# A change to a kernel

A Trainium2 kernel in raw Bass. Each change is traced through the code before it is run; then its result is given, and at the end why.

## The inputs

From the reference program:

~~~python
D_MODEL = 1024
BATCH = 1
SEQ = 256
DEPTH = 2
SC_WIDTH = D_MODEL // 2
SC_KERNEL = 3
MLA_HEADS = 8
MLA_NOPE = 64
MLA_ROPE = 32
MLA_V = 64
MLA_Q_RANK = 384
MLA_KV_RANK = 256
ROPE_BASE = 10000.0
Q_BLOCK = 128
IN_COLS = 3 * SC_WIDTH + MLA_Q_RANK + MLA_KV_RANK + MLA_ROPE
MIX_WIDTH = SC_WIDTH + MLA_HEADS * MLA_V
CONF_KERNEL = 31
CONF_WIDTH = D_MODEL
D_FF = 4 * D_MODEL
N_EVEN = (DEPTH + 1) // 2
N_ODD = DEPTH // 2
EPS = 1e-6
DEPTH_2 = 1
HEAD_DIM = 64
ROPE_THETA = 10000.0
NORM_EPS = 1e-6
NEG_INF = -1e30
DIFF_HEADS = 4
DIFF_V_DIM = 2 * HEAD_DIM
DIFF_WIDTH = DIFF_HEADS * DIFF_V_DIM
NSA_HEADS = 8
NSA_KV_GROUPS = 2
NSA_HEADS_PER_GROUP = NSA_HEADS // NSA_KV_GROUPS
NSA_WIDTH = NSA_HEADS * HEAD_DIM
KV_COLS = NSA_KV_GROUPS * HEAD_DIM
CMP_BLOCK = 32
CMP_STRIDE = 16
CMP_HIDDEN = 4 * HEAD_DIM
SLC_BLOCK = 64
SLC_TOPK = 16
WINDOW = 512
NSA_Q_BLOCK = 64
N_BRANCHES = 3
MIX_WIDTH_2 = DIFF_WIDTH + NSA_WIDTH
_drawn_inputs = setup_inputs
def setup_inputs(seed=0):
    out = dict(first_inputs(seed))
    for name, value in second_inputs(seed + 1).items():
        if name != "x":
            out[name + "_2"] = value
    return out
def setup_inputs(seed=0):
    import zlib
    import numpy as np
    out = dict(_drawn_inputs(seed))
    spreads = {}
    factors = {'even_q_norm': 8.0,
     'even_kv_norm': 7.534,
     'odd_b_pw1': 3.904,
     'odd_ln_b': 4.138,
     'lambda_q1_2': 200.0,
     'lambda_q2_2': 8.0,
     'lambda_k2_2': 8.0,
     'diff_subln_2': 3.244,
     'k_cmp_pos_2': 64.0,
     'v_cmp_pos_2': 4.585,
     'ffn_post_norm_2': 3.014,
     'lambda_k1_2': 8.0,
     'k_cmp_w1_2': 5.223,
     'k_cmp_w2_2': 5.025}
    for name, (base, spread) in spreads.items():
        noise = np.random.default_rng([zlib.crc32(name.encode()), seed]).standard_normal(out[name].shape)
        drawn = base * np.exp(spread * noise) if base else spread * noise
        out[name] = jnp.asarray(drawn.astype(out[name].dtype))
    for name, factor in factors.items():
        out[name] = (out[name] * factor).astype(out[name].dtype)
    return out
~~~

## The kernel

This version passes the check below. Parts that the changes do not touch are left out, as marked.

~~~python
from contextlib import ExitStack
import numpy as np
import concourse.bass as bass
from concourse import mybir
F32 = mybir.dt.float32
F32R = mybir.dt.float32r
BF16 = mybir.dt.bfloat16
I32 = mybir.dt.int32
ALU = mybir.AluOpType
ACT = mybir.ActivationFunctionType
AX = mybir.AxisListType.X
ds = bass.ds
P = 128
T = 256
M = T // P
# ... lines 16 to 27 left out
FFT = 128
BLOCKS = 3
# ... lines 30 to 32 left out
HD = 64
# ... lines 34 to 52 left out
def shape_constants():
# ... lines 54 to 57 left out
    inv = (1.0 / (np.float32(10000.0) ** (np.arange(0, HD, 2, dtype=np.float32) / np.float32(HD)))).astype(np.float32)
# ... lines 59 to 74 left out
    half = np.arange(1, FFT // 2)
    k = np.concatenate([half, half, [FFT // 2, 0]])
    is_sin = np.arange(FFT) // (FFT // 2 - 1) == 1
    is_sin[FFT - 2:] = False
    weight = np.where(np.arange(FFT) < FFT - 2, 2.0, 1.0) / FFT
    def wave(sin, at):
        angle = 2 * np.pi * ((np.outer(at, k)) % FFT) / FFT
        return np.where(sin[None, :], np.sin(angle), np.cos(angle))
    row = np.arange(P)
    tokens = (row, P + row, np.where(row < 64, P + row, row))
    both = np.arange(FFT) < FFT - 2
    for i, (first, end) in enumerate(SPANS):
        at = tokens[i] - (first - CONV_PAD)
        inside = (at >= 0) & (at < FFT)
        c[:, C_FWD + i * P:C_FWD + (i + 1) * P] = np.where(inside[:, None], wave(is_sin, at), 0.0)
        at = tokens[i] - first
        inside = (tokens[i] >= first) & (tokens[i] < end)
        g1 = wave(is_sin, at) * weight
        g2 = wave(~is_sin, at) * weight * np.where(is_sin, 1.0, -1.0) * both
# ... lines 94 to 99 stand in the diff
    c[0:TAPS, C_TAPS:C_TAPS + P] = 0.5 * wave(np.zeros(FFT, bool), t)
    c[0:TAPS, C_TAPS + P:C_TAPS + 2 * P] = 0.5 * wave(np.ones(FFT, bool), t) * both
    return c
STAGES = [("w_in_gate", 2), ("w_in_tall", 3), ("w_in_conv", 4), ("w_uq", 2), ("w_ukv", 1), ("w_out", 4),
          ("mlp0", 4 * MLP_BLOCKS), ("pw1", 8), ("pw2", 4), ("mlp1", 4 * MLP_BLOCKS),
          ("w_in_2", 12), ("cmp", 4), ("w_out_2", 4), ("ffn", 3 * FF_BLOCKS)]
FIRST = {}
_n = 0
for _name, _count in STAGES:
    FIRST[_name] = _n
# ... lines 110 to 112 left out
assert FIRST["ffn"] % RING == 0
# ... lines 114 to 126 left out
def two_blocks(nc, a, out):
    with ExitStack() as ctx:
# ... lines 129 to 131 left out
        def S(name):
            if name not in sems:
                sems[name] = ctx.enter_context(nc.semaphore(name))
            return sems[name]
# ... lines 136 to 140 left out
        hl2 = sb("hl2", [P, 5, 2 * T], F32R)
# ... lines 142 to 144 left out
        col = sb("col", [P, 1, P])
# ... lines 146 to 150 left out
        def AR(at, *dims, p=P, p0=0):
            n = int(np.prod(dims))
            v = arena[p0:p0 + p, at:at + n]
            if len(dims) == 2:
                return v.rearrange("p (a b) -> p a b", a=dims[0])
            if len(dims) == 3:
                return v.rearrange("p (a b c) -> p a b c", a=dims[0], b=dims[1])
            if len(dims) == 4:
                return v.rearrange("p (a b c d) -> p a b c d", a=dims[0], b=dims[1], c=dims[2])
            return v
# ... lines 161 to 176 left out
        zz = [AR(1536 * i, 2, BLOCKS, T) for i in range(2)]
        fwd_t, inv_t = AR(3072, BLOCKS, P), AR(3456, 2 * BLOCKS, P)
# ... lines 179 to 191 stand in the diff
        tok2 = AR(0, 2048)
        nqt = [v.rearrange("p (a b d) -> p a b d", a=4, b=3) for v in (
# ... lines 194 to 205 left out
        kcv = hl2[:, :, :].rearrange("p a b -> p (a b)")[:, 0:1088].rearrange("p (a i w) -> p a i w", a=2, i=2)
# ... lines 207 to 263 left out
        def vcol(name, i, n=1):
            return col[:, 0, VC[name] + i:VC[name] + i + n]
# ... lines 266 to 274 stand in the diff
            v = ps[:, bank:bank + 4, :].rearrange("p b (h t) -> p (b h) t", h=2)
            return v[:, k0:k0 + n, :]
# ... lines 277 to 295 left out
        pos_cols = col[:, 0, VC["kpos"]:VC["kpos"] + 32].rearrange("p (a j) -> p a j", a=2)
# ... lines 297 to 301 left out
        pw1 = a["odd_w_pw1"][0].rearrange("(k p) (h n) -> p k h n", p=P, h=2)
# ... lines 303 to 327 left out
        for c, (n0, n) in enumerate(W2C):
# ... lines 329 to 334 left out
        def slot_of(n):
            return n % RING if n < FIRST["ffn"] else (n - FIRST["ffn"]) % FF_RING
        def back(n):
            return RING if n < FIRST["ffn"] + FF_RING else FF_RING
        def width_of(n):
            return piece[n][0] * piece[n][1] if n in piece else PIECE
        def parts_of(n):
            if n in piece:
                return len(piece[n][2])
            if n < FIRST["ffn"]:
                return 1
            q = n - FIRST["ffn"]
            return 2 if q < 2 or (q < 2 + 3 * (FF_BLOCKS - 1) and (q - 2) % 3 < 2) else 1
        def landed_at(n):
            return 16 * sum(parts_of(q) for q in range(n + 1) if slot_of(q) == slot_of(n))
# ... lines 350 to 355 stand in the diff
                def load(n):
                    k, w, srcs = piece[n]
                    if n >= back(n):
                        sp.wait_ge(S("w_split"), n - back(n) + 1)
                    dst = pv(raw, n)
                    for i, src in enumerate(srcs):
                        part = w // len(srcs)
                        sp.dma_start(dst[:, :, i * part:(i + 1) * part], src).then_inc(S(f"landed{slot_of(n)}"), 16)
                def load_gain(s, src):
                    if s >= 4:
                        sp.wait_ge(S("gain_used"), max(s, 6) - 3)
                    sp.dma_start(gain[s % 4][:, :], src.partition_broadcast(P)).then_inc(S(f"gain{s % 4}"), 16)
# ... lines 368 to 370 left out
                def load_x(m):
                    sp.dma_start(x[:, m, :], a["x"][0, m * P:(m + 1) * P, :]).then_inc(S(f"x_in{m}"), 16)
                def load_half(n, j):
                    sp.dma_start(pv(raw, n)[:, 2 * j:2 * j + 2, :], piece[n][2][0][:, 2 * j:2 * j + 2, :])\
# ... lines 375 to 382 left out
                def small(dst, src, sem="small"):
                    sp.dma_start(dst, src).then_inc(S(sem), 16)
# ... lines 385 to 392 left out
                sp.dma_start(posi[:, :], a["positions"][0].rearrange("(m p) -> p m", p=P),
                              allow_slow_non_contiguous=True).then_inc(S("small"), 16)
                sp.dma_start(subln, a["diff_subln_2"][0].rearrange("(p o) -> p o", o=1),
                              allow_slow_non_contiguous=True).then_inc(S("small"), 16)
                at = 0
                for src in (a["even_q_norm"][0], a["even_kv_norm"][0], a["lambda_q1_2"][0],
                            a["lambda_k1_2"][0], a["lambda_q2_2"][0], a["lambda_k2_2"][0]):
                    n = src.shape[0]
                    small(bc[:, at:at + n], src.partition_broadcast(P))
                    at += n
                for u in range(2):
                    small(w2k[:, :, u, :], view_k(a["k_cmp_w2_2"][0]))
                small(w2v[:, :, :], view_k(a["v_cmp_w2_2"][0]))
# ... lines 406 to 411 left out
                def load_in_loop(n, i, per, src, cols=None):
                    slot = n % RING if per == 4 else (n - FIRST["ffn"]) % FF_RING
                    sp.wait_ge(S("w_split"), i * per + (n - (RING if per == 4 else FF_RING) + 1))
                    dst = raw[slot][:, :].rearrange("p (k n) -> p k n", k=src.shape[1])
                    if cols is not None:
                        dst = dst[:, :, cols[0]:cols[1]]
                    sp.dma_start(dst, src).then_inc(S(f"landed{slot}"), 16)
                def load_conv():
                    consts = a["shape_constants"]
                    small(arena[:, 3072:4224], consts[:, C_FWD:C_SEL], "dft_in")
                    small(sel_raw.rearrange("p i t -> p (i t)"), consts[:, C_SEL:C_TAPS], "dft_in")
# ... lines 423 to 436 stand in the diff
                            load_in_loop(n + h, turn, 4, mlp1[layer][:, 4 * h:4 * h + 4, ds(i * 512, 512)])
                    def down(n, i, turn):
# ... lines 439 to 441 left out
                    with sp.Fori(1, MLP_BLOCKS) as i:
                        up(n0 + 2 - 4, i, i)
                        down(n0 + 4 - 4, i - 1, i)
                    if layer == 0:
                        load_gain(4, gains[4])
# ... lines 447 to 455 stand in the diff
                load_mlp(1, FIRST["mlp1"])
                load_gain(9, gains[9])
                load_gain(10, gains[10])
                for n in range(FIRST["w_in_2"], FIRST["ffn"]):
                    load(n)
                f0 = FIRST["ffn"]
                def gate_up(n, i, turn):
                    for h in range(2):
                        for g, w in enumerate((w_gate, w_up)):
                            load_in_loop(n + h, turn, 3, w[:, 4 * h:4 * h + 4, ds(i * 256, 256)], (256 * g, 256 * g + 256))
                gate_up(f0, 0, 0)
                with sp.Fori(1, FF_BLOCKS) as i:
                    gate_up(f0 - 1, i, i)
                    load_in_loop(f0 + 1, i, 3, w_down[:, ds((i - 1) * 2, 2), :])
                sp.wait_ge(S("pe_piece"), f0)
                load_gain(11, gains[11])
                n = N_PIECES - 1
                sp.wait_ge(S("w_split"), n - FF_RING + 1)
                sp.dma_start(raw[slot_of(n)][:, :].rearrange("p (k n) -> p k n", k=2),
                             w_down[:, 2 * FF_BLOCKS - 2:2 * FF_BLOCKS, :]).then_inc(S(f"landed{slot_of(n)}"), 16)
                for m in range(M):
                    for h in range(2):
                        sp.wait_ge(S("x_new"), 4 * 5 + 2 * m + h + 1)
                        sp.dma_start(out[0, m * P:(m + 1) * P, 512 * h:512 * h + 512], x[:, m, 512 * h:512 * h + 512])\
                            .then_inc(S("stored"), 16)
                sp.wait_ge(S("stored"), 16 * 2 * M)
            @block.gpsimd
            def _(gp):
                me = Steps(gp, S("pool_step"))
                cursor = [0]
                def hi(n):
                    gp.wait_ge(S(f"landed{slot_of(n)}"), landed_at(n))
                    if n >= back(n):
                        gp.wait_ge(S("pe_piece"), n - back(n) + 1)
                    w = width_of(n)
                    gp.tensor_scalar(w_hi[slot_of(n)][:, 0:w], raw[slot_of(n)][:, 0:w], 1.0, 0.0,
                                     ALU.mult, ALU.add).then_inc(S("w_hi"), 1)
# ... lines 493 to 515 left out
                def row_rsqrt(dst, sums, m, eps=EPS):
                    squares[0] += 2
                    gp.wait_ge(S("ssq"), squares[0])
                    h = sums[:, 2 * m:2 * m + 1]
                    me.link(gp.tensor_scalar(h, h, sums[:, 2 * m + 1:2 * m + 2], eps, ALU.add, ALU.add))
                    gp.tensor_tensor(dst[:, m:m + 1], h, mhalf[:, 0:1], ALU.pow).then_inc(S("rstd"), 1)
                def one_over_square(m):
                    squares[0] += 2
                    gp.wait_ge(S("ssq"), squares[0])
# ... lines 525 to 578 left out
                means = ssx.rearrange("p (m h) -> p m h", m=M)[:, :, 0].unsqueeze(1).to_broadcast([P, 2, M])
# ... lines 580 to 588 left out
                for i, (gate, row) in enumerate(((gate_b, first_row), (gate_c, first_row_2))):
                    gp.wait_ge(S("wide_read"), 2 * i + 2)
                    factor = row.rearrange("p m t -> p (m t)").unsqueeze(1).to_broadcast([P, 4, T])
                    gp.tensor_tensor(gate, gate, factor, ALU.mult).then_inc(S("gate_scaled"), 1)
                gains_product(0, 1)
# ... lines 594 to 600 stand in the diff
                    gp.wait_ge(S("w_hi"), cursor[0])
                    hi_until(n0 + 7)
# ... lines 603 to 670 left out
            def _(dve):
                me = Steps(dve, S("dve_step"))
                link = me.link
                tt, stt, tsc = dve.tensor_tensor, dve.scalar_tensor_tensor, dve.tensor_scalar
# ... lines 675 to 696 left out
                def piece_done(n, turn=0, per=0):
                    dve.wait_ge(S("pe_piece"), turn * per + n + 1)
                def act_lo(src, k0, n, count, scale=1.0):
                    dve.wait_ge(S("act_hi"), count)
                    dst, high = act_hl[:, k0:k0 + n, T:2 * T], act_hl[:, k0:k0 + n, 0:T].bitcast(F32)
                    if scale == 1.0:
                        tt(dst, src, high, ALU.subtract).then_inc(S("act_lo"), 1)
                    else:
                        stt(dst, src, scale, high, ALU.mult, ALU.subtract).then_inc(S("act_lo"), 1)
# ... lines 706 to 713 left out
                def post_gain(m, h=None):
                    if m == 0:
# ... lines 716 to 720 left out
                        dve.wait_ge(S("ssq"), ssqs[0] + 1)
                        link(gain_half(0, 0))
                    else:
                        dve.wait_ge(S("ssq"), ssqs[0] + h + 1)
# ... lines 725 to 773 left out
                def low_tile(m, bank):
                    for k0 in range(0, KD, TILE_STEP[m]):
                        low_half(m, bank, k0)
                def boundary_later(s, last):
# ... lines 778 to 783 left out
                    dve.wait_ge(S("ssq"), base + 3)
# ... lines 785 to 787 left out
                    dve.wait_ge(S("ssq"), base + 4)
# ... lines 789 to 818 left out
                def boundary(s, last):
# ... lines 820 to 825 left out
                    low_tile(0, TURN_BANK[s])
                    post_gain(1, 1)
# ... lines 828 to 834 stand in the diff
                def rope(dst, src, cos, sin, ta, tb, half):
                    idx = (slice(None),) * (len(dst.shape) - 1)
                    first, second = idx + (slice(0, half),), idx + (slice(half, 2 * half),)
                    link(tt(ta, src, cos, ALU.mult))
                    link(tt(tb[first], src[second], sin[first], ALU.mult))
                    link(tt(tb[second], src[first], sin[second], ALU.mult))
                    return tt(dst, ta, tb, ALU.add)
                def first_lo_half(n, j):
                    dve.wait_ge(S("w_hi" if j else "front_hi"), n + 1)
                    c = slice(1024 * j, 1024 * j + 1024)
                    ins = tt(w_lo[n][:, c], raw[n][:, c], w_hi[n][:, c].bitcast(F32), ALU.subtract)
# ... lines 846 to 871 left out
                dve.tensor_copy(col[:, 0, 0:VROWS], ps[:, ACC + 3, 0:VROWS]).then_inc(S("cols_read"), 1)
# ... lines 873 to 881 left out
                dve.wait_ge(S("small"), 16 * 12)
# ... lines 883 to 980 left out
                tt(gate_b, gate_b, gate_c, ALU.mult).then_inc(S("ya"), 1)
# ... lines 982 to 1045 left out
                def gated(b):
                    for m in range(M):
                        dve.wait_ge(S("gate_tanh"), 2 * b + m + 1)
                        stt(nrm[:, m, T * b:T * b + T], eg[:, m, :], 1.0, ps[:, PW_BANKS[b][m], 0:T], ALU.add, ALU.mult)\
                            .then_inc(S("u"), 1)
                def filtered(b):
                    for i, blks in enumerate((slice(0, 2), slice(2, 3))):
                        dve.wait_ge(S("fwd"), 2 * b + i + 1)
                        if i == 0:
                            dve.wait_ge(S("pq_out"), 2)
                            if b >= 2:
# ... lines 1057 to 1082 stand in the diff
                for m in range(M):
                    row_stats(m, 1)
# ... lines 1085 to 1219 left out
                def compressed_shift():
# ... lines 1221 to 1229 left out
                    tt(pcv, pcv, cmx.unsqueeze(2).to_broadcast([P, 16, 15]), ALU.subtract).then_inc(S("cshift"), 1)
# ... lines 1231 to 1289 left out
                def silu_gate(i, first=False):
                    for j in range(2):
                        dve.wait_ge(S("ff_half"), 2 * i + j + 1)
                        dst = (gsum, usum)[j]
# ... lines 1294 to 1302 left out
                    tt(hb[:, 0:2, :], gsum, usum, ALU.mult).then_inc(S("ff_hidden"), 1)
# ... lines 1304 to 1330 left out
            def _(act):
# ... lines 1332 to 1334 left out
                def small(dst, src, sem="small"):
                    act.dma_start(dst, src).then_inc(S(sem), 16)
# ... lines 1337 to 1340 left out
                def piece_done(n, turn=0, per=0):
                    act.wait_ge(S("pe_piece"), turn * per + n + 1)
                def act_high(src, k0, n, scale=1.0):
                    f(act_hl[:, k0:k0 + n, 0:T], src, ACT.Copy, scale=scale).then_inc(S("act_hi"), 1)
                turns, outs = [0], [0]
                def hi(n):
                    act.wait_ge(S(f"landed{slot_of(n)}"), landed_at(n))
                    if n >= back(n):
                        act.wait_ge(S("pe_piece"), n - back(n) + 1)
                    act.wait_ge(S("w_hi"), n)
                    w = width_of(n)
                    f(w_hi[slot_of(n)][:, 0:w], raw[slot_of(n)][:, 0:w], ACT.Copy).then_inc(S("w_hi"), 1)
                squares = [0]
                def square(m, src, total, at=0):
                    squares[0] += 1
                    f(junk[:, m, at:at + src.shape[1]], src, ACT.Square, scale=1.0 / D ** 0.5, accum_out=total)\
                        .then_inc(S("ssq"), 1)
# ... lines 1358 to 1370 left out
                def high_tile(m, bank):
                    n = TILE_STEP[m]
                    for k0 in range(0, KD, n):
                        turns[0] += 1
                        act.wait_ge(S("turned"), turns[0])
                        f(act_hl[:, k0:k0 + n, m * P:(m + 1) * P], turned_part(bank, m, k0, n), ACT.Copy)\
                            .then_inc(S("act_hi"), 1)
# ... lines 1378 to 1381 left out
                def boundary_later(s, last):
# ... lines 1383 to 1385 left out
                    hi(last + 2)
                    high_tile(0, TURN_BANK[s])
                    post_square(1, 1, last)
                    if s == 4:
                        hi(last + 4)
                        x_squares(s, 0)
                        high_tile(1, TURN_BANK[s])
# ... lines 1393 to 1395 left out
                    high_tile(1, TURN_BANK[s])
                    hi(last + 3)
                    if s < 5:
                        hi(last + 4)
                    x_squares(s, 1)
                    act.wait_ge(S("ssq"), squares[0])
                def boundary(s, last):
                    post_square(0, 0, last)
                    post_square(0, 1, last)
                    x_squares(s, 0)
                    post_square(1, 0, last)
# ... lines 1407 to 1415 stand in the diff
                        act.wait_ge(S("turned"), turns[0])
                        act_high(turned(bank, 2 * j, 2), 2 * j, 2)
# ... lines 1418 to 1423 left out
                def first_high(i):
                    m, k0, n = FIRST_STEPS[i]
                    act.wait_ge(S("turned"), FIRST_TURNS.index(i) + 1)
                    for k in range(k0, k0 + n):
                        ins = f(act_hl[:, k, m * P:(m + 1) * P], first_turned(m, k), ACT.Copy, scale=gain_col[:, k:k + 1])
                    ins.then_inc(S("act_hi"), 1)
                def second_piece_half(j):
# ... lines 1431 to 1433 left out
                    f(w_hi[1][:, c], raw[1][:, c], ACT.Copy).then_inc(S("w_hi" if j else "front_hi"), 1)
# ... lines 1435 to 1477 left out
                for i, (k, n) in enumerate(((0, 2), (2, 2), (4, 1))):
                    act.wait_ge(S("lat_turned"), i + 1)
                    f(hl2[:, k:k + n, 0:T], turned(ACC, k, n), ACT.Copy).then_inc(S("lat_hi"), 1)
# ... lines 1481 to 1485 left out
                for m in range(M):
                    src = tall_out(ACC, m, NH * QKD).rearrange("p (h d) -> p h d", h=NH)[:, :, 0:NOPE]
                    f(qf[:, m, :, 0:NOPE], src, ACT.Copy).then_inc(S("q_nope"), 1)
# ... lines 1489 to 1492 left out
                f(kf[:, 0, :, 0:NOPE], kv_0[:, :, 0:NOPE], ACT.Copy).then_inc(S("kv_0"), 1)
                def queries_copied(j):
                    act.wait_ge(S("q_turned"), j + 1)
                    f(qT[0:QKD, 2 * j:2 * j + 2, :], ps[0:QKD, ACC + j, :].rearrange("p (h t) -> p h t", h=2),
                      ACT.Copy, scale=float(QKD) ** -0.5).then_inc(S("qT"), 1)
# ... lines 1498 to 1537 left out
                hi(c + 10)
                prob_turned(6)
                head_pair(1)
                prob_turned(7)
# ... lines 1542 to 1547 stand in the diff
                        for j in range(2):
                            if j == 0:
                                act.wait_ge(S("front_out"), blocks + i + 1)
                            else:
                                piece_done(n0 + 1 if turn is None else n0 + 3, 0 if turn is None else turn, 4)
                            if turn is not None:
                                act.wait_ge(S("hidden"), 2 * blocks + 2 * i - 1 + j)
                            f(htmp[:, 2 * j:2 * j + 2, :], ps[:, UP + 2 * j:UP + 2 * j + 2, T:2 * T], ACT.Copy)\
                                .then_inc(S("half_copied"), 1)
                    def hidden_hi(i, turn, dst=hl2, js=range(2)):
                        for j in js:
                            if turn is not None:
                                piece_done(n0 + 4 + j, turn, 4)
                            act.wait_ge(S("hidden"), 2 * blocks + 2 * i + j + 1)
                            f(dst[:, 2 * j:2 * j + 2, 0:T], hb[:, 2 * j:2 * j + 2, :], ACT.Copy).then_inc(S("hid_hi"), 1)
                    half_copy(0, None)
                    for j in range(2):
                        hidden_hi(0, None, js=(j,))
                        hi(n0 + 4 + j)
                    hi(n0 + 6)
                    with act.Fori(0, MLP_BLOCKS - 2) as i:
                        half_copy(i + 1, i)
                        hidden_hi(i + 1, i)
# ... lines 1571 to 1580 stand in the diff
                    act.wait_ge(S("pq"), j + 1)
                    f(pq[:, j, :], ps[:, FILTER[j]:FILTER[j] + 2, :].rearrange("p b n -> p (b n)"), ACT.Copy)\
# ... lines 1583 to 1590 stand in the diff
                        if b:
                            act.wait_ge(S("u"), 2 * b - 1 + m)
                        f(eg[:, m, :], ps[:, PW_BANKS[b][m], T:2 * T], ACT.Tanh, scale=0.5).then_inc(S("gate_tanh"), 1)
# ... lines 1594 to 1599 stand in the diff
                        .then_inc(S("normed_1"), 1)
                def z_even(k):
# ... lines 1602 to 1659 left out
                for m in range(M):
                    f(dv[:, m, :], ps[:, ACC + m, :], ACT.Copy, scale=mix_factor[:, m:m + 1]).then_inc(S("dv"), 1)
# ... lines 1662 to 1667 left out
                def hidden_out():
                    piece_done(FIRST["cmp"] + 3)
                    f(hpre, ps[0:67, ACC, :].rearrange("p (a n) -> p a n", a=2), ACT.Copy).then_inc(S("hpre"), 1)
# ... lines 1671 to 1696 left out
                def probs_turned(u):
# ... lines 1698 to 1702 left out
                    if u < DH:
                        f(pt2[u % 2][:, 0, :], ps[:, UP + 2, 0:384], ACT.Copy).then_inc(S("att_pT"), 1)
                    else:
                        f(pt2[(u - DH) % 4], ps[:, 4:6, 0:384], ACT.Copy).then_inc(S("att_pT"), 1)
# ... lines 1707 to 1757 left out
                def gate_half(i, turn):
# ... lines 1759 to 1767 left out
                    if turn is None:
                        act.wait_ge(S("spread"), 1)
                        f(factor_row, ps[:, ACC, 0:T], ACT.Copy).then_inc(S("factor_row"), 1)
                    act.wait_ge(S("ff_arg"), i + 1)
                    f(esum, esum, ACT.Tanh, scale=0.5).then_inc(S("ff_tanh"), 1)
                def ff_hi(i, dst=hl2):
                    act.wait_ge(S("ff_hidden"), i + 1)
                    f(dst[:, 0:2, 0:T], hb[:, 0:2, :], ACT.Copy, scale=0.5).then_inc(S("ff_hi"), 1)
# ... lines 1776 to 1790 left out
            def _(pe):
                def mm(o, l, r, start, stop):
                    return pe.matmul(o, l, r, start=start, stop=stop, skip_group_check=True)
# ... lines 1794 to 1826 left out
                def tall(n, bank, lhs, lhs_k0, first, last, k, cols, turn_=0, per=0, tiles=range(M), free=True, half=None, apart=2, split=512, low_last=False, k_waits=None):
# ... lines 1828 to 1833 left out
                    for parts in ((0, 2), (1,)) if low_last else ((0, 1, 2),):
                        if parts == (1,):
                            arrived(n, turn_, per)
                        for kk in range(k):
                            if k_waits:
                                need_lows(k_waits[kk])
                            for m in tiles:
                                h = lhs[:, lhs_k0 + kk, m * P:(m + 1) * P]
                                l = lhs[:, lhs_k0 + kk, T + m * P:T + (m + 1) * P]
                                for part in parts:
                                    lt, w = ((h, wh), (h, wl), (l, wh))[part]
# ... lines 1845 to 1853 left out
                def tall_by_tile(n, lhs, first=False, waits=None, turn_bank=None):
# ... lines 1855 to 1874 left out
                def turn_m(bank, m):
                    for j in range(2):
                        turn_half(bank, m, j)
# ... lines 1878 to 1886 left out
                def wide_by_tile(n, turn_bank, out=False):
# ... lines 1888 to 1894 left out
                    for m in range(M):
                        if m == 1:
                            turn_half(turn_bank, 1, 1)
                        for h in range(2):
                            pe.wait_ge(S("w_hi"), n + h + 1)
                            wh = pv_hl(w_hi, n + h)
                            for kk in range(4):
# ... lines 1902 to 1904 left out
                                for c in range(4):
                                    ins = mm(by_tile(ps[:, UP + c, :], m), wh[:, kk, c * P:(c + 1) * P],
# ... lines 1907 to 1916 left out
                def turn_normed():
                    for k in range(KD):
                        for m in range(M):
                            if k == 0:
                                keep_warm(SPEC + 1, 10 if m == 0 else 4)
                            if m == 0:
                                pe.wait_ge(S("normed"), normed[0] + k // 4 + 1)
                            elif k < 6:
                                pe.wait_ge(S("normed_1"), k // 4 + 1)
# ... lines 1926 to 1931 stand in the diff
                                pe.wait_ge(S("z_odd" if k % 2 else "z"), k // 2 - 1)
                            ins = turn(z_bank(k)[:, m * P:(m + 1) * P], nrm[:, m, k * P:(k + 1) * P])
# ... lines 1934 to 1948 left out
                def first_highs(h, kk, m):
                    wh, k = pv_hl(w_hi, n + h), 4 * h + kk
                    pe.wait_ge(S("front_hi" if kk < 2 else "w_hi"), h + 1)
                    need_lows(next(i + 1 for i, (m_, k0, n_) in enumerate(FIRST_STEPS) if m_ == m and k0 <= k < k0 + n_))
# ... lines 1953 to 2090 left out
                tall_by_tile(FIRST["w_out"] + 1, [(act_hl, 2), (act_hl, 4), (act_hl, 6)],
                             waits=[("act_lo", lows[0] + 4), None, ("act_lo", lows[0] + 6)], turn_bank=TURN_BANK[1])
                lows[0] += 6
                def mlp(n0, s):
# ... lines 2095 to 2102 left out
                    def down(n, i, per, first):
                        for h in range(2):
                            tall(n + h, ACC, hl2, 2 * h, first and h == 0, False, 2, 1024, i, per)
# ... lines 2106 to 2116 left out
                    tall(n0 + 4 * last, ACC, hl2, 0, False, False, 2, 1024)
                    tall_by_tile(n0 + 4 * last + 1, [(hl2, 2), (act_hl, 0), (act_hl, 2)],
# ... lines 2119 to 2129 stand in the diff
                            tile_lows(m, 4 * h + kk)
# ... lines 2131 to 2138 stand in the diff
                    arrived(n)
                    for m in range(M):
                        ins = pw_part(n, h, m, PW_BANKS[b][m], (0, 1, 2))
                    ins.then_inc(S("pe_piece"), 1)
                def filter_of(j):
                    for h in range(2):
                        ins = mm(ps[:, FILTER[j] + h, :], taps_t[h][:, j, :], taps_w[h][:, 512 * h:512 * h + 512], True, True)
                    ins.then_inc(S("pq"), 1)
                def forward(b):
                    pe.wait_ge(S("u"), 2 * b + 2)
                    if b == 0:
                        pe.wait_ge(S("pq_out"), 2)
                    else:
                        pe.wait_ge(S("zz"), 2 * b)
                    for blk in range(BLOCKS):
                        if blk == MIDDLE:
                            pe.wait_ge(S("u_mid"), 2 * b + 2)
                        src = u_mid if blk == MIDDLE else nrm[:, blk, T * b:T * b + T]
                        ins = mm(ps[:, SPEC + blk // 2, T * (blk % 2):T * (blk % 2) + T], fwd_t[:, blk, :], src,
                                 blk in (0, MIDDLE), True)
                        if blk:
# ... lines 2160 to 2200 stand in the diff
                ins.then_inc(S("pe_piece"), 1)
# ... lines 2202 to 2214 stand in the diff
                        pw(b + 1, 1)
                    if b:
# ... lines 2217 to 2220 left out
                tall_by_tile(FIRST["pw2"] + 1, [(act_hl, 2), (act_hl, 4), (act_hl, 6)],
                             waits=[("act_lo", lows[0] + j) for j in (3, 4, 5)], turn_bank=TURN_BANK[3])
# ... lines 2223 to 2225 left out
                def narrow(j, m, low):
                    w = pv((w_hi, w_lo)[low], n + j)
                    for kk in range(2):
                        at = act_hl[:, 2 * j + kk, :]
                        for t0 in (0,) if low else (0, T):
                            lt = at[:, t0 + m * P:t0 + (m + 1) * P]
                            for i, (c0, c1) in enumerate(((0, 512), (512, 792))):
                                ins = mm(ps[:, ACC + 2 * m + i, 0:c1 - c0], lt, w[:, kk, c0:c1],
# ... lines 2234 to 2388 left out
                def compressed_kv():
                    pe.wait_ge(S("hidc"), 1)
                    pe.wait_ge(S("small"), 16 * 12)
# ... lines 2392 to 2469 left out
                tall_by_tile(FIRST["w_out_2"] + 1, [(act_hl, 2), (act_hl, 4), (act_hl, 6)],
                             waits=[None, None, ("act_lo", lows[0])], turn_bank=TURN_BANK[5])
# ... lines 2472 to 2514 left out
~~~

## The check

Each version is built for the chip and then run in the instruction-level simulator with its race detector on. The run must end, and the outputs must be finite and agree with the reference within bounds. A version can fail by a data race, a semaphore race, a deadlock, NaN or inf, wrong values, a read of memory that it has not written, or a refusal by the build. The simulator fills memory that was never written with NaN and refuses most reads of bytes that still belong to an earlier tile.

## Change 1, to the kernel above

~~~diff
--- before.py
+++ after.py
@@ -94,6 +94,8 @@
         for j, g in enumerate((g1, g2)):
             col = C_INV + (2 * i + j) * P
             c[:, col:col + P] = np.where(inside[:, None], g, 0.0).T
+            if j == 1:
+                c[FFT - 1, col:col + P] = inside
     for i in range(2):
         c[[32 * i, 64 + 32 * i], C_SEL + i * P:C_SEL + (i + 1) * P] = 1.0
     t = np.arange(TAPS)
@@ -179,13 +181,13 @@
         u_mid = AR(4224, T)
         taps_t = [AR(4608, 2, P, p=TAPS, p0=p0) for p0 in (0, 64)]
         taps_w = [AR(4864, D, p=TAPS, p0=p0) for p0 in (0, 64)]
-        rawb = AR(5888, 2048)
+        pw_rows = AR(5888, 4, 2, 256)
+        raw_pw2 = AR(10240, 512)
         sel_raw = AR(7936, 2, P)
         pq = AR(8192, 2, D)
         eg = AR(10240, 2, T)
-        bias_pw1 = hl2[:, 0:2, :].rearrange("p a n -> p (a n)")
-        bias_rest = hl2[:, 2:4, :].rearrange("p a n -> p (a n)")
-        bias_pw2, bias_dw = bias_rest[:, 0:512], bias_rest[:, 512:1024]
+        bias_pw2 = hl2[:, 0, :]
+        FREE = FFT - 2
         sel = hl2[:, 4, 0:2 * P].rearrange("p (i t) -> p i t", i=2)
         zb = AR(0, 8, T)
         eb = AR(7152, 8, T)
@@ -266,9 +268,10 @@
         ps = ctx.enter_context(nc.psum_tensor("ps", [P, 8, 512], F32))
         ACC, UP = 0, 4
         TURN_BANK = (ACC, ACC, ACC, ACC, UP, ACC)
-        PW_BANKS = ((4, 5), (1, 3), (4, 5), (4, 5))
+        PW_BANKS = ((4, 5), (1, 3), (4, 5), (1, 3))
         SPEC = 6
-        FILTER = (SPEC, ACC)
+        FILTER = (ACC, ACC + 2)
+        SECOND_BANK = (None, ACC, UP, ACC, UP, ACC)
         def tall_out(bank, m, width=1024):
             return ps[:, bank + 2 * m:bank + 2 * m + 2, :].rearrange("p b n -> p (b n)")[:, 0:width]
         def turned(bank, k0, n):
@@ -350,6 +353,10 @@
         def pv(tile, n):
             k, w = piece[n][0:2]
             return tile[slot_of(n)][:, 0:k * w].rearrange("p (k n) -> p k n", k=k)
+        def bias_rows(queue, b):
+            src = a["odd_b_dw"][0, T * b:T * b + T].partition_broadcast(2)
+            for blk in range(BLOCKS):
+                queue.dma_start(zz[b % 2][FREE:P, 1, blk, :], src).then_inc(S("bias_rows"), 16)
         with nc.Block() as block:
             @block.sync
             def _(sp):
@@ -423,14 +430,10 @@
                     for h in range(2):
                         small(taps_t[h].rearrange("p i t -> p (i t)"), consts[0:TAPS, C_TAPS:C_ALL], "dft_in")
                         small(taps_w[h], a["odd_w_dw"][0], "dft_in")
-                    b_pw1 = a["odd_b_pw1"].rearrange("o (h b n) -> o b h n", h=2, b=4)
                     sp.wait_ge(S("bias_zero"), 1)
                     for p0 in range(0, P, 32):
                         r = p0 // 32 % 2
-                        row = rawb[p0:p0 + 1, :]
-                        small(row[:, 0:1024].rearrange("p (b h n) -> p b h n", b=2, h=2), b_pw1[:, 2 * r:2 * r + 2], "dft_in")
-                        small(row[:, 1024:1536], a["odd_b_pw2"][:, 512 * r:512 * r + 512], "dft_in")
-                        small(row[:, 1536:2048], a["odd_b_dw"][:, 512 * r:512 * r + 512], "dft_in")
+                        small(raw_pw2[p0:p0 + 1, :], a["odd_b_pw2"][:, 512 * r:512 * r + 512], "dft_in")
                 def load_mlp(layer, n0):
                     def up(n, i, turn):
                         for h in range(2):
@@ -447,9 +450,16 @@
                         load_conv()
                     down(n0 + 4 * MLP_BLOCKS - 2, MLP_BLOCKS - 1, 0)
                 load_mlp(0, FIRST["mlp0"])
+                for h in range(2):
+                    small(pw_rows[:, :, h, :], a["odd_b_pw1"][0, 1024 * h:1024 * h + 1024]
+                          .rearrange("(b n) -> b n", b=4).partition_broadcast(P), "pw_rows")
                 load_gain(5, gains[5])
                 load_gain(6, gains[6])
                 for n in range(FIRST["pw1"], FIRST["mlp1"]):
+                    if n == FIRST["pw1"] + 4:
+                        sp.wait_ge(S("ssq"), 16)
+                        for b in range(2):
+                            bias_rows(sp, b)
                     load(n)
                 load_gain(7, gains[7])
                 load_gain(8, gains[8])
@@ -594,7 +604,7 @@
                 def mlp(n0, s):
                     hi_until(n0 + 3)
                     if s == 0:
-                        gp.memset(rawb, 0.0).then_inc(S("bias_zero"), 1)
+                        gp.memset(raw_pw2, 0.0).then_inc(S("bias_zero"), 1)
                     else:
                         gains_product(2, 7)
                     cursor[0] = n0 + 7
@@ -828,7 +838,7 @@
                     post_add(1)
                     lo_half(last + 2, 0)
                     pre_tile(1, g + 1)
-                    low_tile(1, TURN_BANK[s])
+                    low_tile(1, SECOND_BANK[s])
                     lo_half(last + 2, 1)
                     norms[0] += 2
                     dve.sem_inc(S("gain_used"), 2)
@@ -1057,26 +1067,24 @@
                                 dve.wait_ge(S("inv"), 2 * (b - 2) + 2)
                         n = blks.stop - blks.start
                         spec = ps[:, SPEC + i, 0:n * T].rearrange("p (k t) -> p k t", k=n)
-                        for j in range(2):
-                            filt = pq[:, j, T * b:T * b + T].unsqueeze(1).to_broadcast([P, n, T])
-                            ins = tt(zz[b % 2][:, j, blks, :], spec, filt, ALU.mult)
+                        for j, k in enumerate((P, FREE)):
+                            filt = pq[0:k, j, T * b:T * b + T].unsqueeze(1).to_broadcast([k, n, T])
+                            ins = tt(zz[b % 2][0:k, j, blks, :], spec[0:k], filt, ALU.mult)
                         ins.then_inc(S("zz"), 1)
-                def bias_low(i, dst):
-                    dve.wait_ge(S("bias_hi"), i + 1)
-                    tt(dst[64:P, :], rawb[64:P, 1024 * i:1024 * i + 1024], dst[64:P, :].bitcast(F32),
+                def bias_low():
+                    dve.wait_ge(S("bias_hi"), 1)
+                    tt(bias_pw2[64:P, :], raw_pw2[64:P, :], bias_pw2[64:P, :].bitcast(F32),
                        ALU.subtract).then_inc(S("bias_lo"), 1)
                 def row_stats(m, h):
                     dve.wait_ge(S("inv"), 2 * (2 * h + 1) + m + 1)
                     link(dve.bn_stats(bns[:, m, h, :], ps[:, ACC + 2 * m + h, :]))
                 n = FIRST["pw1"]
-                bias_low(0, bias_pw1)
+                bias_low()
                 lo_until(n + 3)
                 for b in range(4):
                     gated(b)
                     lo_until(n + 2 * b + 4)
                     filtered(b)
-                    if b == 0:
-                        bias_low(1, bias_rest)
                     lo_until(n + 2 * b + 5)
                 row_stats(0, 0)
                 row_stats(1, 0)
@@ -1407,9 +1415,8 @@
                     high_tile(0, TURN_BANK[s])
                     post_square(1, 1, last)
                     x_squares(s, 1)
-                    high_tile(1, TURN_BANK[s])
-                    for n in range(last + 3, min(last + 4, FIRST["ffn"] + 2) + 1):
-                        hi(n)
+                    high_tile(1, SECOND_BANK[s])
+                    hi(last + 3)
                 def high_of_turned(bank, pairs):
                     for j in range(pairs):
                         turns[0] += 1
@@ -1542,6 +1549,10 @@
                 head_pair(2)
                 head_pair(3)
                 boundary_later(1, FIRST["mlp0"] - 1)
+                def pw_bias(b):
+                    for m in range(M):
+                        f(ps[:, PW_BANKS[b][m], :], pw_rows[:, b].rearrange("p h n -> p (h n)"), ACT.Copy)\
+                            .then_inc(S("pw_bias"), 1)
                 def mlp(n0, s):
                     blocks = MLP_BLOCKS * s
                     def half_copy(i, turn):
@@ -1571,10 +1582,12 @@
                     half_copy(MLP_BLOCKS - 1, MLP_BLOCKS - 2)
                     hidden_hi(MLP_BLOCKS - 1, None, act_hl)
                     if s == 0:
-                        act.wait_ge(S("dft_in"), 16 * 18)
+                        act.wait_ge(S("dft_in"), 16 * 10)
                         f(sel, sel_raw, ACT.Copy)
                         piece_done(n0 + 4 * MLP_BLOCKS - 4)
-                        f(bias_pw1, rawb[:, 0:1024], ACT.Copy).then_inc(S("bias_hi"), 1)
+                        f(bias_pw2, raw_pw2, ACT.Copy).then_inc(S("bias_hi"), 1)
+                        act.wait_ge(S("pw_rows"), 16 * 2)
+                        pw_bias(0)
                     (boundary if s == 0 else boundary_later)(2 * s + 2, n0 + 4 * MLP_BLOCKS - 1)
                 mlp(FIRST["mlp0"], 0)
                 def filter_out(j):
@@ -1583,8 +1596,10 @@
                         .then_inc(S("pq_out"), 1)
                 filter_out(0)
                 filter_out(1)
-                piece_done(FIRST["pw1"] - 3)
-                f(bias_rest, rawb[:, 1024:2048], ACT.Copy).then_inc(S("bias_hi"), 1)
+                act.wait_ge(S("pq_out"), 2)
+                pw_bias(1)
+                hi(FIRST["pw1"] + 3)
+                act.wait_ge(S("bias_lo"), 1)
                 for b in range(4):
                     piece_done(FIRST["pw1"] + 2 * b + 1)
                     for m in range(M):
@@ -1594,6 +1609,11 @@
                     for m, half in enumerate((slice(64, P), slice(0, 64))):
                         act.wait_ge(S("u"), 2 * b + m + 1)
                         f(u_mid[half, :], nrm[half, m, T * b:T * b + T], ACT.Copy).then_inc(S("u_mid"), 1)
+                    if b < 2:
+                        pw_bias(b + 2)
+                    else:
+                        act.wait_ge(S("inv"), 2 * (b - 2) + 2)
+                        bias_rows(act, b)
                 act.wait_ge(S("ln_shift"), 1)
                 for h in (slice(0, 512), slice(512, 768)):
                     f(nrm[:, 1, h], tall_out(ACC, 1)[:, h], ACT.Identity, bias=ln_shift, scale=rstd[:, 1:2])\
@@ -1926,6 +1946,8 @@
                             else:
                                 pe.wait_ge(S("normed_last"), 1)
                             if m == 1 and k in (4, 6):
+                                if k == 4:
+                                    pe.wait_ge(S("bias_lo"), 1)
                                 for b in (range(3) if k == 4 else (3,)):
                                     mm(ps[:, ACC + b, :], sel[:, b % 2, :], bias_pw2, True, False)
                             if m == 0 and k >= 4:
@@ -2119,11 +2141,7 @@
                                  waits=[None, ("hid_lo", done + 1), ("hid_lo", done + 2)],
                                  turn_bank=TURN_BANK[2 * s + 2])
                 mlp(FIRST["mlp0"], 0)
-                def pw_bias(b):
-                    for m in range(M):
-                        mm(ps[:, PW_BANKS[b][m], :], sel[:, b // 2, :], bias_pw1[:, 512 * (b % 2):512 * (b % 2) + 512],
-                           b > 0, False)
-                def pw_part(n, h, m, bank, parts, by_lows=False, first=False):
+                def pw_part(n, h, m, bank, parts, by_lows=False):
                     wh, wl = pv_hl(w_hi, n), pv_hl(w_lo, n)
                     for kk in range(4):
                         if by_lows:
@@ -2131,8 +2149,7 @@
                         high = act_hl[:, 4 * h + kk, m * P:(m + 1) * P]
                         low = act_hl[:, 4 * h + kk, T + m * P:T + (m + 1) * P]
                         for lt, w in [((high, wh), (low, wh), (high, wl))[i] for i in parts]:
-                            ins = mm(ps[:, bank, :], lt, w[:, kk, :], first, h == 1 and kk == 3)
-                            first = False
+                            ins = mm(ps[:, bank, :], lt, w[:, kk, :], False, h == 1 and kk == 3)
                     return ins
                 def pw(b, h):
                     n = FIRST["pw1"] + 2 * b + h
@@ -2160,41 +2177,41 @@
                             ins.then_inc(S("fwd"), 1)
                 def inverse(b):
                     q, at = b // 2, T * (b % 2)
-                    if b % 2 == 0:
-                        pe.wait_ge(S("bias_lo"), 2)
-                        for m in range(M):
-                            mm(ps[:, ACC + 2 * m + q, :], sel[:, q, :], bias_dw, True, False)
                     def direct(m):
                         for j in range(2):
                             ins = mm(ps[:, ACC + 2 * m + q, at:at + T], inv_t[:, 2 * m + j, :], zz[b % 2][:, j, m, :],
-                                     False, True)
+                                     b % 2 == 0 and j == 0, True)
                         return ins
+                    pe.wait_ge(S("bias_rows"), 16 * BLOCKS * max(b + 1, 2))
                     pe.wait_ge(S("zz"), 2 * b + 1)
                     direct(0)
+                    if b % 2 == 0:
+                        direct(1)
                     pe.wait_ge(S("zz"), 2 * b + 2)
                     for j in range(2):
                         for m, half in enumerate((slice(64, P), slice(0, 64))):
                             ins = mm(ps[half, ACC + 2 * m + q, at:at + T], inv_t[:, 2 * MIDDLE + j, half],
                                      zz[b % 2][:, j, MIDDLE, :], False, True)
-                            if j and m == 0:
+                            if j and (m == 0 or b % 2 == 0):
                                 ins.then_inc(S("inv"), 1)
-                    direct(1).then_inc(S("inv"), 1)
+                    if b % 2:
+                        direct(1).then_inc(S("inv"), 1)
                 n = FIRST["pw1"]
                 for m in range(M):
                     if m == 1:
-                        pe.wait_ge(S("dft_in"), 16 * 18)
+                        pe.wait_ge(S("dft_in"), 16 * 10)
                         filter_of(0)
-                        turn_m(ACC, 1)
+                        turn_m(SECOND_BANK[2], 1)
                         filter_of(1)
                     for h in range(2):
                         pe.wait_ge(S("w_hi"), n + h + 1)
-                        pw_part(n + h, h, m, PW_BANKS[0][m], (0, 1), by_lows=True, first=h == 0)
+                        if h == 0:
+                            pe.wait_ge(S("pw_bias"), m + 1)
+                        pw_part(n + h, h, m, PW_BANKS[0][m], (0, 1), by_lows=True)
                     if m == 0:
                         arrived(n)
                         pw_part(n, 0, 0, PW_BANKS[0][0], (2,))
                 pw_part(n, 0, 1, PW_BANKS[0][1], (2,)).then_inc(S("pe_piece"), 1)
-                pe.wait_ge(S("bias_lo"), 1)
-                pw_bias(0)
                 arrived(n + 1)
                 for m in range(M):
                     ins = pw_part(n + 1, 1, m, PW_BANKS[0][m], (2,))
@@ -2202,13 +2219,7 @@
                 lows[0] += TILE_LOWS
                 for b in range(4):
                     if b < 3:
-                        if b == 2:
-                            pe.wait_ge(S("u"), 6)
-                        if b == 1:
-                            pe.wait_ge(S("u"), 2)
-                        if b == 0:
-                            pe.wait_ge(S("pq_out"), 2)
-                        pw_bias(b + 1)
+                        pe.wait_ge(S("pw_bias"), 2 * (b + 2))
                         pw(b + 1, 0)
                     forward(b)
                     if b < 3:
~~~

### Trace

1. The hunks, in order:
 - `shape_constants`: row 127 of each j = 1 inverse matrix becomes `inside`.
 - Arena: `rawb` becomes `pw_rows` (5888–7935) and `raw_pw2` (10240–10751, over `eg`). `bias_pw2` is `hl2[:, 0, :]`, and `FREE` = 126.
 - Banks: `PW_BANKS[3]` is (1, 3), `FILTER` is (0, 2), and `SECOND_BANK` is new.
 - `bias_rows`: three DMAs into rows 126–127 of `zz[b % 2]`, j = 1, on semaphore `bias_rows`.
 - SP: fewer `dft_in` loads, two `pw_rows` loads, and `bias_rows` for b = 0, 1 after `ssq` 16.
 - Pool: the memset covers `raw_pw2`.
 - DVE: the second bank in `boundary`, j = 1 products on 126 rows, and one `bias_low`.
 - ACT: one `hi` moved, `pw_bias` writes PSUM, and `bias_rows(act, b)` for b = 2, 3.
 - PE: bias matmuls removed, start flags changed, `inverse` reordered, new waits.

2. Inverse constants. `g2` carries `* both`, so rows 126 and 127 were zero. Row 127 is now one for tokens inside the block's span, and row 126 stays zero. `zz` row 127 holds `odd_b_dw`, so the product adds the bias at each inside token. Row 126 multiplies finite bias values by zero. The DVE writes `[0:k]` with k = 126 for j = 1 and leaves the two rows alone. The values close.

3. Arena sizes. `pw_rows` is 4·2·256 = 2048 columns, ending at 7936 where `sel_raw` starts. `pq` covers 8192–10239. `raw_pw2` shares bytes with `eg`. Could the first Tanh overwrite it before the low half is computed? ACT runs `act.wait_ge(S("bias_lo"), 1)` before the b loop, and that increment is on the DVE instruction that reads `raw_pw2`. Closed. The earlier occupant of 10240 is in lines left out.

4. `dft_in` count. One arena load, one `sel_raw`, four taps loads and four `raw_pw2` rows make 10, matching `16 * 10`. `pw_rows` has two loads and the wait is 32. Both are totals.

5. `hl2[:, 0, :]`. ACT writes it after `piece_done(n0 + 4 * MLP_BLOCKS - 4)`, the piece whose `tall` reads `hl2` from k = 0 for two blocks. The later piece starts at `(hl2, 2)`. PE waits for `bias_lo` before the pw2 bias matmuls. Closed.

6. Turning banks. `turned_part` is left out. Its layout can be inferred only from the old schedule, where `filter_of(1)` wrote banks 0–1 right after tile 1 was turned at ACC, so tile 1 lies in bank + 2 and + 3. With UP it takes 6–7, away from PW banks 4, 5. `filter_of(0)` writes 0–1 after PE has consumed tile 0's lows. `filter_of(1)` writes 2–3 after tile 1's norm, which follows the reads of the down output. `forward(0)` writes 6–7 after tile 1's lows. No conflict is visible.

7. Seeding PSUM from ACT. The Trainium skill's PSUM page warns that an ACT write neither sets nor clears the written-bits, and that a matmul without the start flag adds only where the bit is set. Are the bits set?
 - Banks 4, 5 at b = 0: the last up block filled both halves, since `half_copy` reads columns T to 2T of UP and the hidden path reads the rest. The starting lines are partly left out; the expected state is set.
 - Banks 1, 3 at b = 1: `filter_of` writes 512 columns of FILTER[j] + 1 with start true, on all 128 partitions. Set.
 - Banks 4, 5 at b = 2 and banks 1, 3 at b = 3: the preceding `pw` leaves them set. `inverse(0)` and `inverse(1)` start only in banks 0 and 2.
 The seed is therefore added, as far as the printed lines show.

8. `pw_bias` counts: 2, 4, 6, 8 after b = 0 to 3. PE waits for `m + 1`, then `2 * (b + 2)` = 4, 6, 8. ACT writes b + 2 after `u` reaches 2b + 2, so the DVE reads of that bank are over, and Tanh precedes them. `pw_bias(1)` waits for `pq_out` 2. `inverse(2)` starts banks 1, 3 after `forward(3)` has waited for `u` 8, so `pw(3)` has been read. Closed.

9. `inverse` start flags. For even b, `direct(m)` starts with j = 0 and clears the bank, then the middle block accumulates. For odd b, columns T to 2T have clear bits. In tile 1 the middle writes partitions 0–63 first, then `direct(1)` adds there and overwrites the upper quadrants. `inv` gains two per b in both forms. `direct(1)` for even b needs blk 1, which `slice(0, 2)` supplies under `zz` 2b + 1. Closed.

10. Reuse of `zz` rows. `bias_rows(act, 2)` waits for `inv` 2, the end of `inverse(0)`. `bias_rows(act, 3)` waits for `inv` 4, the end of `inverse(1)`. No write overtakes a read. Rows 126–127 and the DVE's rows 0–125 are disjoint.

11. The semaphore `bias_rows`. Each call adds 48. PE waits for `16 * BLOCKS * max(b + 1, 2)`: 96, 96, 144, 192. At b = 0 and 1 the wait covers all six SP DMAs, and ACT's first call needs `inv` 2, after the 96 was met. Exact.

12. At b = 2 the wait is 144, meant for the three DMAs of `bias_rows(act, 2)`. Can increments of `bias_rows(act, 3)` meet it? ACT issues those after `piece_done(pw1 + 7)`, `u` 7 and 8, and `inv` 4. `inv` 4 comes from `inverse(1)`, which waited only for 96. `pw(3, 1)` is issued in PE's b = 2 trip. `u` comes from DVE `gated(3)`, and none of these waits on `bias_rows`. ACT never waits on it either. So the third group can be issued while the second is in flight, before PE has passed 144.

13. Does `inverse(2)` come earlier than that? `forward(3)` waits for `u_mid` 8, which ACT signals just before its `inv` 4 wait and `bias_rows(act, 3)`. The line calling `inverse` under `if b:` is left out, but `inverse(2)` needs `zz` 5 from spectra of `forward(2)` and must follow the read of banks 1, 3. Even if it were placed earlier, ACT's third-group issue depends only on `inverse(1)`, not on `inverse(2)`'s wait.

14. Does the shared ACT queue order them? The DMA page of the Trainium skill says completion is not FIFO per issuing engine, and that two in-flight DMAs sharing a semaphore can let a wait pass early. With a slowest dimension of 2, k is at most 2, so the sequencer posts at least 14 of each 16 at once. Three DMAs of b = 3 add at least 42 before any of their data lands. From 96, the second group's early 42 plus the third's 42 exceed 144. The wait does not prove that `zz[0]` rows 126–127 hold the new bias.

15. Other places. The moved `hi(pw1 + 3)` needs a piece that SP loads before its `ssq` wait, so no cycle appears. Whether `ssq` 16 also frees arena 0–3071 rests on lines left out.

16. Ranking. The 144 wait can be met by increments of either ACT group on any schedule allowed by the code, while other places close or are unseen. Stale bias rows would be the consequence on the chip, but the ambiguous count is what a race detector meets first. The forecast is a semaphore race on `bias_rows`, with doubt only over how strictly same-queue DMAs are treated.

Verdict before the run: it fails with a semaphore race (chance of passing: 30 in 100).

### Result

The version failed with a semaphore race.

~~~text
SemaphoreRace: Activation (I-2379) increments semaphore 120:bias_rows from 144 to 160 and is not ordered after PE (I-4558)'s wait for it >= 144, which can be met by Activation (I-2366) (incremented it to 112), Activation (I-2367) (incremented it to 128), Activation (I-2368) (incremented it to 144) and also by Activation (I-2367) (incremented it to 128), Activation (I-2368) (incremented it to 144) and this update: on hardware the wait may pass after either.
~~~

## Trying a fix

Steps 12 and 14 found it. I-2366 to I-2368 are the b = 2 group, counted from 96 to 144; I-2379 begins the b = 3 group. PE I-4558 is the wait in `inverse(2)`. The third group must be issued only after the second has landed.

~~~diff
--- before.py
+++ after.py
@@ -1614,4 +1614,5 @@
                     else:
                         act.wait_ge(S("inv"), 2 * (b - 2) + 2)
+                        act.wait_ge(S("bias_rows"), 16 * BLOCKS * b)
                         bias_rows(act, b)
                 act.wait_ge(S("ln_shift"), 1)
~~~

ACT now waits for 96 at b = 2, already met through `inv` 2, and for 144 at b = 3. Only the six SP DMAs and the first ACT group can supply 144, so later increments follow every counted one and PE's wait is exact. ACT waits on its own earlier DMAs, so no cycle arises, and no semaphore is added. What remains is a fault hidden behind the race: likely the precision of the unsplit `odd_b_dw` rows, or an arena reuse in left-out lines. Chance of passing: 77 in 100.

The patched version passed the check.

The pass bears out the cause and shows the unsplit `odd_b_dw` rows within the bounds; the patched version was not run on a chip. The patch cures the fault. It gives up the overlap of the two ACT groups, as ACT stalls until the b = 2 rows have landed; at b = 2 the wait only repeats order. The cause's "must be issued only after the second has landed" is too strong: a semaphore for each `zz` buffer would also do.

## Why change 1 failed

The rule is in the message and in the DMA page of the Trainium skill: DMAs in flight on one semaphore can fill each other's count. An increment that a wait does not count is safe when it is ordered after the wait or after the increments counted; here it was neither. Before the change the depthwise bias was loaded once, under a total of `dft_in`, and nothing refilled it.

A chip can be harmed (not run). With at most 2 engines per DMA, at least 14 of 16 are posted at once: 96 + 42 + 14 = 152 passes 144 while row 127 of `zz[0]` may still hold the b = 0 bias.

The trace in hindsight. The forecast was right. Steps 12 and 14 decided it, and both hold; the count of step 14 is 96 + 42 + 42 = 180, above 144.

The words "on any schedule allowed by the code" in step 16 are too wide: where the b = 2 group has landed before the b = 3 group is issued, the b = 2 group alone meets the wait. Step 6 inferred the layout of `turned_part` from the old schedule. Step 7 assumed set bits in banks 4 and 5 at b = 0, with starting lines left out. Step 3 left the earlier occupant of 10240 open, step 13 the call of `inverse`, and step 15 what `ssq` 16 frees. The patched version keeps these lines, so its pass settles for the simulator that none of them makes the check fail.

To carry over. When DMAs that refill several buffers count on one semaphore, check for each wait that every DMA that it does not count is issued after that wait, or after the increments that it counts have arrived. Exact totals do not help where one is not. Order the refills so, let the wait cover all of them, or give each buffer its own semaphore, on which the same rule holds.
